# A change to a kernel

A Trainium2 kernel in raw Bass for eight cores. Each change is traced through the code before it is run; then its result is given, and at the end why.

## The inputs

From the reference program:

~~~python
D_MODEL = 1024
BATCH = 4
SEQ = 4096
DEPTH = 1
HEAD_DIM = 64
FOX_HEADS = 8
NSA_HEADS = 8
NSA_KV_GROUPS = 2
NSA_REP = NSA_HEADS // NSA_KV_GROUPS
CMP_BLOCK = 32
CMP_STRIDE = 16
CMP_HIDDEN = 256
SLC_BLOCK = 64
SLC_TOPK = 16
WINDOW = 512
Q_BLOCK = 128
REL_BUCKETS = 32
REL_MAX_DIST = 128
D_FF = 4 * D_MODEL
RMS_EPS = 1e-6
NEG_INF = -1e30
FORCED_SCORE = 1e4
SCALE = HEAD_DIM ** -0.5
FOX_W = FOX_HEADS * HEAD_DIM
NSA_W = NSA_HEADS * HEAD_DIM
KV_W = NSA_KV_GROUPS * HEAD_DIM
IN_SPLITS = (FOX_W, FOX_W, FOX_W, FOX_HEADS,
             NSA_W, KV_W, KV_W, KV_W, KV_W, KV_W, KV_W, 3 * NSA_HEADS,
             D_MODEL, D_MODEL)
IN_WIDTH = sum(IN_SPLITS)
def setup_inputs(seed: int = 0) -> dict:
    key = jax.random.key(seed)
    ks = jax.random.split(key, 20)
    def w(k, shape, fan_in):
        return jax.random.normal(k, shape, jnp.float32) * fan_in ** -0.5
    def gain(k, shape):
        return 1.0 + 0.05 * jax.random.normal(k, shape, jnp.float32)
    nrm = lambda k, shape: jax.random.normal(k, shape, jnp.float32)
    L = DEPTH
    return {
        "x": nrm(ks[0], (BATCH, SEQ, D_MODEL)),
        "rel_bias_table": 0.5 * nrm(ks[1], (REL_BUCKETS, NSA_HEADS)),
        "g_attn": gain(ks[2], (L, D_MODEL)),
        "w_in": w(ks[3], (L, D_MODEL, IN_WIDTH), D_MODEL),
        "b_forget": 3.0 + 0.5 * nrm(ks[4], (L, FOX_HEADS)),
        "cmp_pe_k": 0.5 * nrm(ks[5], (L, CMP_BLOCK, HEAD_DIM)),
        "cmp_w1_k": w(ks[6], (L, CMP_BLOCK * HEAD_DIM, CMP_HIDDEN), CMP_BLOCK * HEAD_DIM),
        "cmp_w2_k": w(ks[7], (L, CMP_HIDDEN, HEAD_DIM), CMP_HIDDEN),
        "cmp_pe_v": 0.5 * nrm(ks[8], (L, CMP_BLOCK, HEAD_DIM)),
        "cmp_w1_v": w(ks[9], (L, CMP_BLOCK * HEAD_DIM, CMP_HIDDEN), CMP_BLOCK * HEAD_DIM),
        "cmp_w2_v": w(ks[10], (L, CMP_HIDDEN, HEAD_DIM), CMP_HIDDEN),
        "w_br_fox": w(ks[11], (L, FOX_W, D_MODEL), FOX_W),
        "w_br_nsa": w(ks[12], (L, NSA_W, D_MODEL), NSA_W),
        "w_out": w(ks[13], (L, D_MODEL, D_MODEL), D_MODEL),
        "g_mlp": gain(ks[14], (L, D_MODEL)),
        "w_ff1": w(ks[15], (L, D_MODEL, D_FF), D_MODEL),
        "w_ff2": w(ks[16], (L, D_FF, D_MODEL), D_FF),
        "g_final": gain(ks[17], (D_MODEL,)),
    }
~~~

## The kernel

This version passes the check below. Parts that the changes do not touch are left out, as marked.

~~~python
import math
import contextlib
import numpy as np
import concourse.bass as bass
import concourse.mybir as mybir
from concourse.bass_utils import run_bass_kernel_spmd
F32 = mybir.dt.float32
BF16 = mybir.dt.bfloat16
ALU = mybir.AluOpType
AF = mybir.ActivationFunctionType
AX = mybir.AxisListType
SCALE = 0.125
EPS = 1e-6
BIG = 30000.0
class Sig:
    def __init__(self, nc, st, name, known, noted):
        self.sem = st.enter_context(nc.semaphore(name))
        self.n = 0
        self.known = known.get(name)
        self.noted = noted.setdefault(name, {})
    def up(self, key=None, by=1):
        self.n += by
        self.noted[key] = self.n
        return self.sem, by
    def at(self, key=None):
        return self.sem, 1 if self.known is None else self.known[key]
    def last(self):
        return self.sem, self.n
def _rel_bucket(dist):
    n = np.maximum(dist, 0)
    nf = np.maximum(n, 16).astype(np.float32)
    log_b = 16 + (np.log(nf / np.float32(16)) / np.float32(math.log(128 / 16)) * np.float32(16)).astype(np.int32)
    return np.where(n < 16, n, np.minimum(log_b, 31)).astype(np.int64)
def _onehot_dist(dist, valid):
    oh = np.zeros((32, dist.size), np.float32)
    b = _rel_bucket(dist)
    idx = np.nonzero(valid)[0]
    oh[b[idx], idx] = 1.0
    return oh
def _onehot_or_off(dist, valid):
    return np.concatenate([_onehot_dist(dist, valid), (~valid).astype(np.float32)[None, :]], axis=0)
def swap_tiles(a, par):
    if par == 0:
        return a
    v = a.reshape(*a.shape[:-1], -1, 2, 128)
    return v[..., ::-1, :].reshape(a.shape)
# ... lines 47 to 71 left out
        cur = qpos // 64
# ... lines 73 to 75 left out
        add = np.where(forced, 1e4, np.where(valid, 0.0, -1.0)).astype(np.float32)
# ... lines 77 to 82 left out
IN_SHAPES = dict(
# ... lines 84 to 92 left out
    def push(step):
        pend.append(step)
        while sum(s[0] == "pv" for s in pend) > 3:
            yield pend.pop(0)
            while pend and pend[0][0] == "fin":
                ended.add(pend[0])
                yield pend.pop(0)
    def flush():
        while pend:
            ended.add(pend[0])
            yield pend.pop(0)
# ... lines 104 to 137 left out
    def tail(g):
        while ("fin", g, "slc") not in ended:
            yield None
        yield None
        yield None
        yield ("o_tr", g)
        yield None
        yield None
        yield ("o_out", g)
        yield None
    def advance(gen, n):
        for _ in range(n):
            for step in gen:
                if step is None:
                    break
                yield step
    def drain(gen):
        for step in gen:
            if step is not None:
                yield step
    def branch(g, ph, tiles, filler, pace):
        for ti, j in enumerate(tiles):
            if ph == "fox":
                yield ("vp", g, j)
            yield ("qk", g, ph, j, ti)
            yield ("exp", g, ph, j)
            pace[1] += pace[0]
            yield from advance(filler, int(pace[1]))
            pace[1] -= int(pace[1])
            yield from push(("pv", g, ph, j, ti))
        yield from push(("fin", g, ph))
# ... lines 169 to 177 left out
        def next_steps(g=g):
            if g > 0:
                yield from tail(g - 1)
            if g < 15:
                yield from cmp_steps(g + 1)
# ... lines 183 to 197 left out
def units_of(g):
    return list(range(2 * g + 2)), [j for j in range(2 * g - 4, 2 * g + 2) if j >= 0], list(range(2 * g + 2))
FOX_COL = [(h % 2) * 512 + (h // 2) * 128 for h in range(8)]
NSA_COL = [h * 128 for h in range(8)]
def build(nc, known):
    noted = {}
    with contextlib.ExitStack() as st:
        _program(nc, st, known, noted)
    return noted
def _program(nc, st, known, noted):
    D = {k: nc.dram_tensor(k, list(v), F32, kind="ExternalInput").ap() for k, v in IN_SHAPES.items()}
    out = nc.dram_tensor("out", [2048, 1024], F32, kind="ExternalOutput").ap()
    ebs_w = nc.dram_tensor("ebs_w", [8 * 128, 1536], BF16, kind="Internal")
    ebs_s = nc.dram_tensor("ebs_s", [8 * 128, 768], BF16, kind="Internal")
    q_dram = nc.dram_tensor("q_own", [8, 128, 8, 256], BF16, kind="Internal").ap()
    h_dram = nc.dram_tensor("h_own", [8, 128, 8, 256], BF16, kind="Internal").ap()
    ARENA_BYTES = 212800
    arena = st.enter_context(nc.sbuf_tensor("arena", [128, ARENA_BYTES // 2], BF16))
    pairs = [st.enter_context(nc.psum_tensor(f"pair{i}", [128, 1024], F32)) for i in range(4)]
    class Alloc:
        def __init__(self, lo, hi):
            self.lo, self.hi, self.cur = lo, hi, lo
        def get(self, free_shape, dt):
            nel = int(np.prod(free_shape))
            nb = nel * (4 if dt == F32 else 2)
            nb = (nb + 63) // 64 * 64
            off = self.cur
            self.cur += nb
            assert self.cur <= self.hi, ("arena overflow", self.cur, self.hi)
            v = arena[:, off // 2:(off + nel * (4 if dt == F32 else 2)) // 2]
            if dt == F32:
                v = v.bitcast(F32)
            if len(free_shape) == 2:
                v = v.rearrange("p (a b) -> p a b", a=free_shape[0])
            elif len(free_shape) == 3:
                v = v.rearrange("p (a b c) -> p a b c", a=free_shape[0], b=free_shape[1])
            return v
    def bank(i, dt=F32):
        b = pairs[i // 2][:, (i % 2) * 512:(i % 2) * 512 + 512]
        return b if dt == F32 else b.bitcast(BF16)
    def sig(name):
        return Sig(nc, st, name, known, noted)
    A0 = Alloc(0, ARENA_BYTES)
    identb = A0.get([128], BF16)
# ... lines 242 to 245 left out
    EPS_AP = A0.get([1], F32)
    ONE_AP = A0.get([1], F32)
    misc_end = A0.cur
    KF = A0.get([4, 4096], BF16)
    VF = A0.get([32, 8, 65], BF16)
# ... lines 251 to 253 left out
    VS = A0.get([32, 2, 65], BF16)
    KW = A0.get([4096], BF16)
    VW = A0.get([32, 2, 65], BF16)
    NCt = A0.get([32, 8], F32)
    NCB = A0.get([17, 8], F32)
    KCc = A0.get([256], BF16)
    VCA = A0.get([2, 2, 64], BF16)
# ... lines 261 to 263 left out
    AT_ = Alloc(misc_end, misc_end + 32768)
# ... lines 265 to 273 left out
    AW = Alloc(R0, R0 + 32768)
    WKV = AW.get([8, 1800], BF16)
# ... lines 276 to 280 left out
    AA = Alloc(ebw_lo, ARENA_BYTES)
    WQ = AA.get([8, 1048], BF16)
# ... lines 283 to 285 left out
    FLOG = AA.get([32, 8], F32)
# ... lines 287 to 305 left out
    OT = Alloc(R0, ebw_lo).get([8, 2048], BF16)
    AE = Alloc(ebw_lo, ARENA_BYTES)
    EBW = AE.get([6, 8, 128], BF16)
    EBS = AE.get([3, 8, 128], BF16)
    QF = [AE.get([4, 128], BF16) for _ in range(2)]
    QA = [AE.get([8, 128], BF16) for _ in range(2)]
# ... lines 312 to 315 left out
    EV = AE.get([8, 65], F32)
# ... lines 317 to 333 left out
    PN = AE.get([128], BF16)
    vma = [AE.get([128], F32) for _ in range(2)]
    AF1 = Alloc(misc_end, R0)
    WG = AF1.get([8, 2048], BF16)
    WBF = AF1.get([4, 1024], BF16)
    WBN = AF1.get([4, 1024], BF16)
    AF1.cur = max(AF1.cur, kf_end)
    hT4 = [AF1.get([8, 512], BF16) for _ in range(2)]
# ... lines 342 to 345 left out
    f1_end = AF1.cur
    gfr = AF1.get([1024], F32)
    AFM = Alloc(ebw_lo, ARENA_BYTES)
    MT = AFM.get([8, 2048], BF16)
    WO = AFM.get([8, 1024], BF16)
    xt2 = [AFM.get([1024], F32) for _ in range(2)]
    AF2 = Alloc(misc_end, f1_end)
    ATt = AF2.get([32, 512], BF16)
    x1s = AF2.get([4, 1024], F32)
    FF1 = [AFM.get([8, 512], BF16)] + [AF2.get([8, 512], BF16) for _ in range(2)]
    h2T = AF2.get([8, 512], BF16)
    AF3 = Alloc(AF1.cur, ebw_lo)
    FF2 = [AF3.get([4, 1024], BF16) for _ in range(3)]
    xn2 = [AF3.get([1024], BF16) for _ in range(2)]
    ss2 = [AF3.get([1], F32) for _ in range(2)]
    rs2 = [AF3.get([1], F32) for _ in range(2)]
    sqr = [AF3.get([512], F32) for _ in range(2)]
    oto = [AF3.get([1024], F32) for _ in range(2)]
    CONV = {}
    conv_jobs = []
    for nm, (r_, c_) in (("wg", (1024, 2048)), ("wbf", (512, 1024)), ("wbn", (512, 1024)), ("wo", (1024, 1024)),
                         ("wf1", (1024, 4096)), ("wf2", (4096, 1024))):
        dst = nc.dram_tensor(nm + "_bf", [r_, c_], BF16, kind="Internal").ap()
# ... lines 369 to 380 left out
    xo_v = D["xo"].rearrange("(j p) n -> j p n", p=128)
    wg_v = CONV["wg"].rearrange("(c p) n -> p c n", p=128)
    wf1_v = CONV["wf1"].rearrange("(c p) n -> p c n", p=128)
    wf2_v = CONV["wf2"].rearrange("(c p) n -> p c n", p=128)
    gat_b = gat.rearrange("p (d o) -> p d o", o=1).broadcast_to([128, 8, 128])
    gml_b = gml.rearrange("p (d o) -> p d o", o=1).broadcast_to([128, 8, 128])
    ORDER = list(slot_order())
# ... lines 388 to 400 left out
    ld_wb, ld_wo, ld_gfr = sig("ld_wb"), sig("ld_wo"), sig("ld_gfr")
    ld_x2 = [sig(f"ld_x2{i}") for i in range(2)]
    ld_f1 = [sig(f"ld_f1{i}") for i in range(3)]
    ld_f2 = [sig(f"ld_f2{i}") for i in range(3)]
    st_out = [sig(f"st_out{i}") for i in range(2)]
    a_step, v_step = sig("a_step"), sig("v_step")
# ... lines 407 to 410 left out
    f_mm, g_wo, g_tr, g_f1, g_f2 = sig("f_mm"), sig("g_wo"), sig("g_tr"), sig("g_f1"), sig("g_f2")
# ... lines 412 to 414 left out
    f_ga, f_gb, g_rs, g_sq, h_sq, h_rs = sig("f_ga"), sig("f_gb"), sig("g_rs"), sig("g_sq"), sig("h_sq"), sig("h_rs")
# ... lines 416 to 420 left out
    f_t, g_x1, g_hT, g_at, h_x1, h_o = sig("f_t"), sig("g_x1"), sig("g_hT"), sig("g_at"), sig("h_x1"), sig("h_o")
    e_vpP, e_pmP, k_bf, e_onw, o_nb, f_mt, g_xn = (sig("e_vpP"), sig("e_pmP"), sig("k_bf"), sig("e_onw"), sig("o_nb"), sig("f_mt"),
                                                   sig("g_xn"))
    def fm_out(stl, n):
        return (a_fmA if n in (1, 3, 7, 9, 11, 13, 15, 16) else a_fmD).at((stl, n))
    def vp_done(g, j):
        return (e_vpD if j % 2 == 0 else e_vpP).at((g, j))
    def scores(u):
        return pairs[place[u] % 2]
    def branch_before(g, ph):
        return {"fox": (g - 1, "slc"), "win": (g, "fox"), "slc": (g, "win")}[ph]
    def sp(e):
# ... lines 433 to 493 left out
        for stl in range(2):
            for i in range(2):
                e.dma_start(out=hT4[stl][:, :, i * 256:i * 256 + 256], in_=h_dram[2 * stl + i]).then_inc(*ld_h[stl].up((stl, i), 16))
        e.wait_ge(*o_out.at(15))
        e.dma_start(out=WO[:, :, :], in_=CONV["wo"].rearrange("(c p) n -> p c n", p=128)).then_inc(*ld_wo.up("wo", 16))
        e.dma_start(out=gfr, in_=D["gfin"].partition_broadcast(128)[:, 0, :]).then_inc(*ld_gfr.up("gfr", 16))
        for j in range(2):
            e.dma_start(out=xt2[j], in_=xo_v[j]).then_inc(*ld_x2[j].up(j, 16))
        for d in range(8):
            e.dma_start(out=FF1[0][:, d, :], in_=wf1_v[:, d, 0:512]).then_inc(*ld_f1[0].up((0, d), 16))
        for stl in range(2, 4):
            e.wait_ge(*f_mm.at((stl - 2, 7, 1)))
            for i in range(2):
                e.dma_start(out=hT4[stl % 2][:, :, i * 256:i * 256 + 256], in_=h_dram[2 * stl + i]).then_inc(*ld_h[stl % 2].up((stl, i), 16))
        e.wait_ge(*f_mt.at((3, 7)))
        e.wait_ge(*f_mm.at((3, 7, 3)))
        for stl in range(4):
            for tt in range(4):
                j = stl * 4 + tt
                if j >= 2:
                    e.wait_ge(*g_x1.at((j - 2, 1)))
                    e.dma_start(out=xt2[j % 2], in_=xo_v[j]).then_inc(*ld_x2[j % 2].up(j, 16))
            for fc in range(8):
                n = stl * 8 + fc
                if n >= 3:
                    e.wait_ge(*g_f1.at((n - 3, 3)))
                if n > 0:
                    for d in range(8):
                        e.dma_start(out=FF1[n % 3][:, d, :], in_=wf1_v[:, d, fc * 512:(fc + 1) * 512]).then_inc(*ld_f1[n % 3].up((n, d), 16))
            for fc in range(8):
                n = stl * 8 + fc
                if n >= 3:
                    e.wait_ge(*g_f2.at(n - 3))
                for q4 in range(4):
                    e.dma_start(out=FF2[n % 3][:, q4, :], in_=wf2_v[:, fc * 4 + q4, :]).then_inc(*ld_f2[n % 3].up((n, q4), 16))
            for tt in range(4):
                j = stl * 4 + tt
                e.wait_ge(*h_o.at(j))
                e.dma_start(out=out[j * 128:(j + 1) * 128, :], in_=oto[j % 2]).then_inc(*st_out[j % 2].up(j, 16))
        e.wait_ge(*st_out[0].at(14))
        e.wait_ge(*st_out[1].at(15))
    def pool(e):
        e.dma_start(out=identb, in_=D["ident"][:, :]).then_inc(*ld_const.up("ident", 16))
        e.dma_start(out=mb[0], in_=D["mb0"][:, :]).then_inc(*ld_const.up("mb0", 16))
        e.dma_start(out=mb[1], in_=D["mb1"][:, :]).then_inc(*ld_const.up("mb1", 16))
# ... lines 539 to 546 left out
        for stl in range(8):
# ... lines 548 to 569 left out
        for s in ORDER:
# ... lines 571 to 601 left out
            elif kind == "fin" and s[2] == "win":
                e.wait_ge(*k_on.at((g, 1)))
                e.wait_ge(*e_fin.at((g, "win")))
                e.tensor_tensor(onw, onc[g % 2], onw, ALU.add).then_inc(*e_onw.up(g))
            elif kind == "fin" and s[2] == "slc":
                e.wait_ge(*e_fin.at((g, "slc")))
                e.wait_ge(*e_onw.at(g))
                if g > 0:
                    e.wait_ge(*o_tr.at(g - 1))
                e.tensor_tensor(onb, onw, ons, ALU.add).then_inc(*o_nb.up(g))
        for stl in range(4):
            for c in range(8):
                tsl = slice(stl * 512, (stl + 1) * 512)
                e.wait_ge(*f_t.at((stl, c, 1)))
                e.tensor_tensor(MT[:, c, tsl], t1, t2, ALU.add).then_inc(*f_mt.up((stl, c)))
        for j in range(16):
            e.wait_ge(*g_rs.at(j))
            e.tensor_scalar(xn2[j % 2], x1s[:, j % 4, :], rs2[j % 2], 1.0, ALU.mult, ALU.mult).then_inc(*g_xn.up(j))
    def act(e):
# ... lines 621 to 623 left out
        for n in range(3):
            e.wait_ge(*t_w.at(("w", n)))
            e.activation(roww[0:8, n * 512:(n + 1) * 512], bank(n + 1)[0:8, 0:512], AF.Exp).then_inc(*t_x.up(("w", n)))
        for n in range(2):
            w_ = 512 if n == 0 else 256
            e.wait_ge(*t_w.at(("s", n)))
            e.activation(rows_[0:8, n * 512:n * 512 + w_], bank(n + 4)[0:8, 0:w_], AF.Exp).then_inc(*t_x.up(("s", n)))
        for stl in range(8):
            for tt in range(4):
# ... lines 633 to 675 left out
        for s in ORDER:
# ... lines 677 to 691 left out
            elif kind == "c_exp":
# ... lines 693 to 698 left out
                for rr in range(2):
                    r = pr * 2 + rr
                    e.activation(sb[:, r, 0:ncol], bank(6 + pr)[:, rr * 256:rr * 256 + ncol], AF.Exp, scale=SCALE,
                                 accum_out=lsum[:, grp * 4 + r:grp * 4 + r + 1]).then_inc(*k_ex.up((g, grp, r)))
        for stl in range(4):
            for c in range(8):
                n = stl * 8 + c
                if n > 0:
                    e.wait_ge(*f_t.at(((n - 1) // 8, (n - 1) % 8, 1)))
                e.wait_ge(*f_mm.at((stl, c, 0)))
                e.activation(sga, bank(0)[:, 0:512], AF.Sigmoid).then_inc(*f_ga.up((stl, c)))
                e.wait_ge(*f_mm.at((stl, c, 1)))
                e.activation(sgb, bank(1)[:, 0:512], AF.Sigmoid).then_inc(*f_gb.up((stl, c)))
        for stl in range(4):
            for tt in range(4):
                j = stl * 4 + tt
                b = j % 2
                e.wait_ge(*g_x1.at((j, 1)))
                if j == 0:
                    e.wait_ge(*f_mt.at((3, 7)))
                if j >= 2:
                    e.wait_ge(*g_tr.at(j - 2))
                e.activation(xn2[b], x1s[:, tt, :], AF.Square, accum_out=ss2[b]).then_inc(*a_step.up(("g", j)))
                e.wait_ge(*a_step.at(("g", j)))
                if j >= 2:
                    e.wait_ge(*g_xn.at(j - 2))
                e.activation(rs2[b], ss2[b], AF.Ln, bias=EPS_AP, scale=1.0 / 1024).then_inc(*a_step.up(("g1", j)))
                e.wait_ge(*a_step.at(("g1", j)))
                e.activation(rs2[b], rs2[b], AF.Exp, scale=-0.5).then_inc(*g_rs.up(j))
            for ffc in range(32):
                n = stl * 32 + ffc
                e.wait_ge(*g_f1.at((n // 4, n % 4)))
                if n >= 2:
                    e.wait_ge(*g_at.at(n - 2))
                e.activation(sqr[n % 2], bank(2 + ffc % 4)[:, 0:512], AF.Square).then_inc(*g_sq.up(n))
            for tt in range(4):
                j = stl * 4 + tt
                b = j % 2
                e.wait_ge(*h_x1.at((j, 1)))
                if j >= 2:
                    e.wait_ge(*st_out[b].at(j - 2))
                e.activation(oto[b], x1s[:, tt, :], AF.Square, accum_out=ss2[b]).then_inc(*h_sq.up(j))
                e.wait_ge(*h_sq.at(j))
                e.activation(rs2[b], ss2[b], AF.Ln, bias=EPS_AP, scale=1.0 / 1024).then_inc(*a_step.up(("h1", j)))
                e.wait_ge(*a_step.at(("h1", j)))
                e.activation(rs2[b], rs2[b], AF.Exp, scale=-0.5).then_inc(*h_rs.up(j))
    def norm_act(e, j):
        b = j % 2
        e.wait_ge(*ld_x[b].at(j))
        if j >= 2:
            e.wait_ge(*a_tr.at(j - 2))
        e.activation(xns[b], xts[b], AF.Square, accum_out=sss[b]).then_inc(*a_step.up(("a0", j)))
        e.wait_ge(*a_step.at(("a0", j)))
        e.activation(rstds[b], sss[b], AF.Ln, bias=EPS_AP, scale=1.0 / 1024).then_inc(*a_step.up(("a1", j)))
        e.wait_ge(*a_step.at(("a1", j)))
        e.activation(rstds[b], rstds[b], AF.Exp, scale=-0.5).then_inc(*a_step.up(("a2", j)))
        e.wait_ge(*a_step.at(("a2", j)))
        e.activation(xns[b], xts[b], AF.Copy, scale=rstds[b]).then_inc(*a_xn.up(j))
    def mm(e, o, lhsT, rhs, first, last):
        return e.matmul(o, lhsT, rhs, start=first, stop=last, skip_group_check=True)
    def pe(e):
        def tr_a(j):
            b = j % 2
            e.wait_ge(*a_xn.at(j))
            if j > 1:
                e.wait_ge(*a_hT.at(j - 2))
            for d in range(8):
                i_ = e.transpose(bank(6 + b, BF16)[:, d * 128:(d + 1) * 128], xns[b][:, d * 128:(d + 1) * 128], identb)
            i_.then_inc(*a_tr.up(j))
# ... lines 768 to 783 left out
        for stl in range(8):
# ... lines 785 to 869 left out
        for s in ORDER:
            kind, g = s[0], s[1]
            if kind == "qk":
# ... lines 873 to 875 left out
                S = scores(u)
# ... lines 877 to 903 left out
            elif kind == "pv":
# ... lines 905 to 915 left out
                for h in range(8):
                    if ti == 0 and h % 4 == 0 and (g, ph) != (0, "fox"):
                        e.wait_ge(*e_ev.at((*branch_before(g, ph), h // 4)))
                    V = VPs[j % 4][:, h, :] if ph == "fox" else (VW if ph == "win" else VS)[:, j, h // 4, :]
# ... lines 920 to 964 left out
            elif kind == "c_pn":
                e.wait_ge(*k_top.at((g, 1)))
                e.transpose(bank(6, BF16)[:, 0:128], PN, identb).then_inc(*k_pn.up(g))
            elif kind == "o_tr":
                e.wait_ge(*o_nb.at(g))
# ... lines 970 to 977 left out
        e.wait_ge(*ld_wg[0].at("b"))
        e.wait_ge(*ld_wb.at("n"))
        for stl in range(4):
# ... lines 981 to 983 left out
            for c in range(8):
# ... lines 985 to 996 left out
                i_.then_inc(*f_mm.up((stl, c, 1)))
                e.wait_ge(*(f_t.at((*prev, 0)) if n else o_out.at(15)))
                for d in range(4):
                    i_ = mm(e, bank(2)[:, 0:512], WBF[:, d, c * 128:(c + 1) * 128], OT[:, d, tsl], d == 0, d == 3)
                i_.then_inc(*f_mm.up((stl, c, 2)))
                if n > 0:
                    e.wait_ge(*f_t.at((*prev, 1)))
                for d in range(4):
                    i_ = mm(e, bank(3)[:, 0:512], WBN[:, d, c * 128:(c + 1) * 128], OT[:, 4 + d, tsl], d == 0, d == 3)
                i_.then_inc(*f_mm.up((stl, c, 3)))
        e.wait_ge(*ld_wo.at("wo"))
        e.wait_ge(*f_t.at((3, 7, 1)))
        e.wait_ge(*f_mt.at((3, 7)))
        for stl in range(4):
            for tt in range(4):
                t0 = stl * 512 + tt * 128
                j = stl * 4 + tt
                if j >= 4:
                    e.wait_ge(*h_x1.at((j - 4, 1)))
                for half in range(2):
                    for d in range(8):
                        i_ = mm(e, bank(tt * 2 + half)[:, 0:512], MT[:, d, t0:t0 + 128], WO[:, d, half * 512:(half + 1) * 512], d == 0, d == 7)
                    i_.then_inc(*g_wo.up((j, half)))
            for tt in range(4):
                j = stl * 4 + tt
                e.wait_ge(*g_xn.at(j))
                e.wait_ge(*(g_hT.at(j - 2) if tt >= 2 else g_x1.at((stl * 4, 1))))
                for d in range(8):
                    i_ = e.transpose(bank(tt % 2, BF16)[:, d * 128:(d + 1) * 128], xn2[j % 2][:, d * 128:(d + 1) * 128], identb)
                i_.then_inc(*g_tr.up(j))
            e.wait_ge(*g_hT.at(stl * 4 + 3))
            for fc in range(8):
                n = stl * 8 + fc
                e.wait_ge(*ld_f1[n % 3].at((n, 7)))
                for q4 in range(4):
                    ffc = fc * 4 + q4
                    e.wait_ge(*(g_at.at(stl * 32 + ffc - 4) if ffc >= 4 else g_x1.at((stl * 4 + 2, 1))))
                    for d in range(8):
                        i_ = mm(e, bank(2 + ffc % 4)[:, 0:512], FF1[n % 3][:, d, q4 * 128:(q4 + 1) * 128], h2T[:, d, :], d == 0, d == 7)
                    i_.then_inc(*g_f1.up((n, q4)))
            e.wait_ge(*g_at.at(stl * 32 + 31))
            for fc in range(8):
                n = stl * 8 + fc
                e.wait_ge(*ld_f2[n % 3].at((n, 3)))
                for tt in range(4):
                    for q4 in range(4):
# ... lines 1043 to 1046 left out
                i_.then_inc(*g_f2.up(n))
    def dve(v):
# ... lines 1049 to 1060 left out
        v.tensor_scalar(BAx.rearrange("p h k -> p k h"), bank(0)[:, 0:200].rearrange("p (k h) -> p k h", k=25), 8.0, None,
                        ALU.mult).then_inc(*t_bao.up())
        v.wait_ge(*t_bao.at())
        for part in range(3):
# ... lines 1065 to 1069 left out
        def norm_dve(j):
            stl, tt = j // 4, j % 4
            v.wait_ge(*a_tr.at(j))
            if stl >= 2 and tt == 0:
                v.wait_ge(*a_fm.at((stl - 2, 16)))
                v.wait_ge(*st_h[stl % 2].at(stl - 2))
            pv = bank(6 + j % 2, BF16).rearrange("p (d t) -> p d t", d=8)
            v.tensor_tensor(hTs[stl % 2][:, :, tt * 128:(tt + 1) * 128], pv, gat_b, ALU.mult).then_inc(*a_hT.up(j))
# ... lines 1078 to 1080 left out
        for stl in range(8):
# ... lines 1082 to 1138 left out
        for s in ORDER:
# ... lines 1140 to 1246 left out
            elif kind == "c_on":
# ... lines 1248 to 1253 left out
                v.tensor_tensor(onc[g % 2][:, cs, :], bank(7)[:, 0:256].rearrange("p (h d) -> p h d", h=4),
                                coefc[:, cs].rearrange("p (h o) -> p h o", o=1).broadcast_to([128, 4, 64]), ALU.mult).then_inc(*k_on.up((g, grp)))
            elif kind == "c_pno":
                v.wait_ge(*k_pn.at(g))
# ... lines 1258 to 1264 left out
        for stl in range(4):
            for c in range(8):
                n = stl * 8 + c
                if n > 0:
                    v.wait_ge(*f_mt.at(((n - 1) // 8, (n - 1) % 8)))
                v.wait_ge(*f_ga.at((stl, c)))
                v.wait_ge(*f_mm.at((stl, c, 2)))
                v.tensor_tensor(t1, bank(2)[:, 0:512], sga, ALU.mult).then_inc(*f_t.up((stl, c, 0)))
                v.wait_ge(*f_gb.at((stl, c)))
                v.wait_ge(*f_mm.at((stl, c, 3)))
                v.tensor_tensor(t2, bank(3)[:, 0:512], sgb, ALU.mult).then_inc(*f_t.up((stl, c, 1)))
        v.wait_ge(*f_mt.at((3, 7)))
        v.wait_ge(*ld_gfr.at("gfr"))
        for stl in range(4):
            for tt in range(4):
                j = stl * 4 + tt
                v.wait_ge(*ld_x2[j % 2].at(j))
                if j >= 4:
                    v.wait_ge(*h_o.at(j - 4))
                for half in range(2):
                    hs = slice(half * 512, (half + 1) * 512)
                    v.wait_ge(*g_wo.at((j, half)))
                    v.tensor_tensor(x1s[:, tt, hs], bank(tt * 2 + half)[:, 0:512], xt2[j % 2][:, hs], ALU.add).then_inc(*g_x1.up((j, half)))
            for tt in range(4):
                j = stl * 4 + tt
                v.wait_ge(*g_tr.at(j))
                if stl > 0 and tt == 0:
                    v.wait_ge(*g_f1.at((stl * 8 - 1, 3)))
                v.tensor_tensor(h2T[:, :, tt * 128:(tt + 1) * 128], bank(tt % 2, BF16).rearrange("p (d t) -> p d t", d=8), gml_b,
                                ALU.mult).then_inc(*g_hT.up(j))
            for ffc in range(32):
                n = stl * 32 + ffc
                if ffc == 0 and stl > 0:
                    v.wait_ge(*g_f2.at(stl * 8 - 1))
                v.wait_ge(*g_sq.at(n))
                v.scalar_tensor_tensor(ATt[:, ffc, :], bank(2 + ffc % 4)[:, 0:512], 0.0, sqr[n % 2], ALU.is_gt, ALU.mult).then_inc(*g_at.up(n))
            v.wait_ge(*g_f2.at(stl * 8 + 7))
            for tt in range(4):
                j = stl * 4 + tt
                for half in range(2):
                    hs = slice(half * 512, (half + 1) * 512)
                    v.tensor_tensor(x1s[:, tt, hs], bank(tt * 2 + half)[:, 0:512], x1s[:, tt, hs], ALU.add).then_inc(*h_x1.up((j, half)))
                v.wait_ge(*h_rs.at(j))
                v.scalar_tensor_tensor(oto[j % 2], x1s[:, tt, :], rs2[j % 2], gfr, ALU.mult, ALU.mult).then_inc(*h_o.up(j))
    def forget_sums(v):
        v.wait_ge(*d_sum.at())
        tot = bank(1)[:, 0:256].rearrange("p (u w h) -> p u w h", u=16, w=2)
        cum = bank(0)[:, 0:256].rearrange("p (u w h) -> p u w h", u=16, w=2)
        nc4 = NCt.rearrange("p (u w) h -> p u w h", w=2)
        v.memset(NCB[:, 0, :], 0.0)
        v.tensor_copy(duo, tot[:, :, 0, :]).then_inc(*v_step.up("duo"))
        v.wait_ge(*v_step.at("duo"))
        v.scalar_tensor_tensor(nc4[:, :, 1, :], duo, c01[:, 0:1], cum[:, :, 1, :], ALU.mult, ALU.add)
        v.tensor_tensor(duo, duo, tot[:, :, 1, :], ALU.add).then_inc(*v_step.up("duo2"))
        v.tensor_copy(nc4[:, :, 0, :], tot[:, :, 1, :]).then_inc(*v_step.up("n0"))
        v.wait_ge(*v_step.at("n0"))
        v.scalar_tensor_tensor(nc4[:, :, 0, :], nc4[:, :, 0, :], c01[:, 1:2], cum[:, :, 0, :], ALU.mult, ALU.add).then_inc(*v_step.up("n1"))
        v.wait_ge(*v_step.at("n1"))
        for u in range(16):
            v.tensor_tensor(NCB[:, u + 1, :], NCB[:, u, :], duo[:, u, :], ALU.add).then_inc(*v_step.up(("off", u)))
            v.wait_ge(*v_step.at(("off", u)))
        for w in range(2):
            i_ = v.tensor_tensor(nc4[:, :, w, :], nc4[:, :, w, :], NCB[:, 0:16, :], ALU.add)
        i_.then_inc(*v_step.up("nc"))
# ... lines 1329 to 1361 left out
    for core in range(8):
# ... lines 1363 to 1367 left out
    for core in range(8):
# ... lines 1369 to 1371 left out
~~~

## The check

Each version is built for the chip and then run in the instruction-level simulator with its race detector on. The run must end, and the outputs must be finite and agree with the reference within bounds. A version can fail by a data race, a semaphore race, a deadlock, NaN or inf, wrong values, a read of memory that it has not written, or a refusal by the build. The simulator fills memory that was never written with NaN and refuses most reads of bytes that still belong to an earlier tile. The race detector takes semaphore waits and drains, with what follows from them, as order. Queue order serves between TensorE's matmuls and transposes, except in the row-tile case below; on another engine it does not order a compute instruction's write after an earlier compute instruction's read, whatever the distance. It also counts as data races, when nothing orders them, two engines on one PSUM bank and 32-partition quadrant, reads included; two matmuls from different row tiles of one tiling mode into one bank and quadrant; and two Pool instructions in which different Q7 cores both read or both write the same 16 partitions, the cores being counted from each operand's start partition. A wait on an engine's compute instruction covers its earlier compute instructions. Most reads of SBUF or PSUM bytes last written under another tensor's name are refused, padding included.

## Change 1, to the kernel above

~~~diff
--- before.py
+++ after.py
@@ -337,7 +337,9 @@
     WG = AF1.get([8, 2048], BF16)
     WBF = AF1.get([4, 1024], BF16)
     WBN = AF1.get([4, 1024], BF16)
+    x1_0 = AF1.get([4, 1024], F32)
     AF1.cur = max(AF1.cur, kf_end)
+    hT4_lo = AF1.cur
     hT4 = [AF1.get([8, 512], BF16) for _ in range(2)]
     sga = AF1.get([512], F32)
     sgb = AF1.get([512], F32)
@@ -345,22 +347,27 @@
     t2 = AF1.get([512], F32)
     f1_end = AF1.cur
     gfr = AF1.get([1024], F32)
+    h2_0 = AF1.get([8, 512], BF16)
+    xn2 = [AF1.get([1024], BF16) for _ in range(2)]
+    ss2 = [AF1.get([1], F32) for _ in range(2)]
+    rs2 = [AF1.get([1], F32) for _ in range(2)]
     AFM = Alloc(ebw_lo, ARENA_BYTES)
     MT = AFM.get([8, 2048], BF16)
     WO = AFM.get([8, 1024], BF16)
     xt2 = [AFM.get([1024], F32) for _ in range(2)]
-    AF2 = Alloc(misc_end, f1_end)
+    AF2 = Alloc(misc_end, misc_end + 49152)
     ATt = AF2.get([32, 512], BF16)
-    x1s = AF2.get([4, 1024], F32)
     FF1 = [AFM.get([8, 512], BF16)] + [AF2.get([8, 512], BF16) for _ in range(2)]
-    h2T = AF2.get([8, 512], BF16)
+    AF4 = Alloc(hT4_lo, f1_end)
+    x1s = [x1_0, AF4.get([4, 1024], F32)]
+    h2T = [h2_0, AF4.get([8, 512], BF16)]
     AF3 = Alloc(AF1.cur, ebw_lo)
     FF2 = [AF3.get([4, 1024], BF16) for _ in range(3)]
-    xn2 = [AF3.get([1024], BF16) for _ in range(2)]
-    ss2 = [AF3.get([1], F32) for _ in range(2)]
-    rs2 = [AF3.get([1], F32) for _ in range(2)]
+    ss3 = [AF3.get([1], F32) for _ in range(2)]
+    rs3 = [AF3.get([1], F32) for _ in range(2)]
     sqr = [AF3.get([512], F32) for _ in range(2)]
     oto = [AF3.get([1024], F32) for _ in range(2)]
+    ENDS = (1, 2, 3, 0)
     CONV = {}
     conv_jobs = []
     for nm, (r_, c_) in (("wg", (1024, 2048)), ("wbf", (512, 1024)), ("wbn", (512, 1024)), ("wo", (1024, 1024)),
@@ -501,36 +508,50 @@
             e.dma_start(out=xt2[j], in_=xo_v[j]).then_inc(*ld_x2[j].up(j, 16))
         for d in range(8):
             e.dma_start(out=FF1[0][:, d, :], in_=wf1_v[:, d, 0:512]).then_inc(*ld_f1[0].up((0, d), 16))
+        def load_x(j):
+            e.wait_ge(*g_x1.at((j - 2, 1)))
+            e.dma_start(out=xt2[j % 2], in_=xo_v[j]).then_inc(*ld_x2[j % 2].up(j, 16))
+        def load_f1(n):
+            for d in range(8):
+                e.dma_start(out=FF1[n % 3][:, d, :], in_=wf1_v[:, d, (n % 8) * 512:(n % 8 + 1) * 512]).then_inc(*ld_f1[n % 3].up((n, d), 16))
+        def load_f2(n):
+            if n >= 3:
+                e.wait_ge(*g_f2.at(n - 3))
+            for q4 in range(4):
+                e.dma_start(out=FF2[n % 3][:, q4, :], in_=wf2_v[:, (n % 8) * 4 + q4, :]).then_inc(*ld_f2[n % 3].up((n, q4), 16))
+        def store(j):
+            e.wait_ge(*h_o.at(j))
+            e.dma_start(out=out[j * 128:(j + 1) * 128, :], in_=oto[j % 2]).then_inc(*st_out[j % 2].up(j, 16))
         for stl in range(2, 4):
             e.wait_ge(*f_mm.at((stl - 2, 7, 1)))
             for i in range(2):
                 e.dma_start(out=hT4[stl % 2][:, :, i * 256:i * 256 + 256], in_=h_dram[2 * stl + i]).then_inc(*ld_h[stl % 2].up((stl, i), 16))
-        e.wait_ge(*f_mt.at((3, 7)))
+            if stl == 2:
+                for j in range(2, 6):
+                    load_x(j)
         e.wait_ge(*f_mm.at((3, 7, 3)))
+        for n in range(1, 3):
+            load_f1(n)
         for stl in range(4):
-            for tt in range(4):
-                j = stl * 4 + tt
-                if j >= 2:
-                    e.wait_ge(*g_x1.at((j - 2, 1)))
-                    e.dma_start(out=xt2[j % 2], in_=xo_v[j]).then_inc(*ld_x2[j % 2].up(j, 16))
+            for fc in range(2, 8):
+                n = stl * 8 + fc
+                if fc > 2:
+                    e.wait_ge(*g_f1.at((n - 3, 3)))
+                    load_f1(n)
+                if fc == 3 and stl > 0:
+                    for tt in ENDS:
+                        store((stl - 1) * 4 + tt)
+                if 4 <= fc < 8 and stl < 3 and stl * 4 + fc + 2 < 16:
+                    load_x(stl * 4 + fc + 2)
             for fc in range(8):
                 n = stl * 8 + fc
-                if n >= 3:
-                    e.wait_ge(*g_f1.at((n - 3, 3)))
-                if n > 0:
-                    for d in range(8):
-                        e.dma_start(out=FF1[n % 3][:, d, :], in_=wf1_v[:, d, fc * 512:(fc + 1) * 512]).then_inc(*ld_f1[n % 3].up((n, d), 16))
-            for fc in range(8):
-                n = stl * 8 + fc
-                if n >= 3:
-                    e.wait_ge(*g_f2.at(n - 3))
-                for q4 in range(4):
-                    e.dma_start(out=FF2[n % 3][:, q4, :], in_=wf2_v[:, fc * 4 + q4, :]).then_inc(*ld_f2[n % 3].up((n, q4), 16))
-            for tt in range(4):
-                j = stl * 4 + tt
-                e.wait_ge(*h_o.at(j))
-                e.dma_start(out=out[j * 128:(j + 1) * 128, :], in_=oto[j % 2]).then_inc(*st_out[j % 2].up(j, 16))
-        e.wait_ge(*st_out[0].at(14))
+                load_f2(n)
+                if fc < 3 and stl < 3:
+                    e.wait_ge(*g_f1.at((n + 5, 3)))
+                    load_f1(n + 8)
+        for tt in ENDS:
+            store(12 + tt)
+        e.wait_ge(*st_out[0].at(12))
         e.wait_ge(*st_out[1].at(15))
     def pool(e):
         e.dma_start(out=identb, in_=D["ident"][:, :]).then_inc(*ld_const.up("ident", 16))
@@ -609,14 +630,18 @@
                 if g > 0:
                     e.wait_ge(*o_tr.at(g - 1))
                 e.tensor_tensor(onb, onw, ons, ALU.add).then_inc(*o_nb.up(g))
+        def scaled(j):
+            e.wait_ge(*g_rs.at(j))
+            e.tensor_scalar(xn2[j % 2], x1s[j // 4 % 2][:, j % 4, :], rs2[j % 2], 1.0, ALU.mult, ALU.mult).then_inc(*g_xn.up(j))
         for stl in range(4):
             for c in range(8):
                 tsl = slice(stl * 512, (stl + 1) * 512)
                 e.wait_ge(*f_t.at((stl, c, 1)))
                 e.tensor_tensor(MT[:, c, tsl], t1, t2, ALU.add).then_inc(*f_mt.up((stl, c)))
-        for j in range(16):
-            e.wait_ge(*g_rs.at(j))
-            e.tensor_scalar(xn2[j % 2], x1s[:, j % 4, :], rs2[j % 2], 1.0, ALU.mult, ALU.mult).then_inc(*g_xn.up(j))
+                if stl == 1 and c % 2 == 1:
+                    scaled(c // 2)
+        for j in range(4, 16):
+            scaled(j)
     def act(e):
         e.wait_ge(*v_init.at("eps"))
         norm_act(e, 0)
@@ -709,39 +734,48 @@
                 e.activation(sga, bank(0)[:, 0:512], AF.Sigmoid).then_inc(*f_ga.up((stl, c)))
                 e.wait_ge(*f_mm.at((stl, c, 1)))
                 e.activation(sgb, bank(1)[:, 0:512], AF.Sigmoid).then_inc(*f_gb.up((stl, c)))
+                if stl == 1 and c % 2 == 1:
+                    norm_mlp(e, c // 2)
         for stl in range(4):
-            for tt in range(4):
-                j = stl * 4 + tt
-                b = j % 2
-                e.wait_ge(*g_x1.at((j, 1)))
-                if j == 0:
-                    e.wait_ge(*f_mt.at((3, 7)))
-                if j >= 2:
-                    e.wait_ge(*g_tr.at(j - 2))
-                e.activation(xn2[b], x1s[:, tt, :], AF.Square, accum_out=ss2[b]).then_inc(*a_step.up(("g", j)))
-                e.wait_ge(*a_step.at(("g", j)))
-                if j >= 2:
-                    e.wait_ge(*g_xn.at(j - 2))
-                e.activation(rs2[b], ss2[b], AF.Ln, bias=EPS_AP, scale=1.0 / 1024).then_inc(*a_step.up(("g1", j)))
-                e.wait_ge(*a_step.at(("g1", j)))
-                e.activation(rs2[b], rs2[b], AF.Exp, scale=-0.5).then_inc(*g_rs.up(j))
             for ffc in range(32):
                 n = stl * 32 + ffc
                 e.wait_ge(*g_f1.at((n // 4, n % 4)))
                 if n >= 2:
                     e.wait_ge(*g_at.at(n - 2))
                 e.activation(sqr[n % 2], bank(2 + ffc % 4)[:, 0:512], AF.Square).then_inc(*g_sq.up(n))
-            for tt in range(4):
-                j = stl * 4 + tt
-                b = j % 2
-                e.wait_ge(*h_x1.at((j, 1)))
-                if j >= 2:
-                    e.wait_ge(*st_out[b].at(j - 2))
-                e.activation(oto[b], x1s[:, tt, :], AF.Square, accum_out=ss2[b]).then_inc(*h_sq.up(j))
-                e.wait_ge(*h_sq.at(j))
-                e.activation(rs2[b], ss2[b], AF.Ln, bias=EPS_AP, scale=1.0 / 1024).then_inc(*a_step.up(("h1", j)))
-                e.wait_ge(*a_step.at(("h1", j)))
-                e.activation(rs2[b], rs2[b], AF.Exp, scale=-0.5).then_inc(*h_rs.up(j))
+                if ffc < 4 and stl > 0:
+                    norm_out(e, (stl - 1) * 4 + ENDS[ffc])
+                if stl < 3 and ffc % 4 == 0 and 4 <= ffc < 20:
+                    norm_mlp(e, (stl + 1) * 4 + ffc // 4 - 1)
+        for tt in ENDS:
+            norm_out(e, 12 + tt)
+    def norm_mlp(e, j):
+        b = j % 2
+        e.wait_ge(*g_x1.at((j, 1)))
+        if j >= 2:
+            e.wait_ge(*g_tr.at(j - 2))
+        e.activation(xn2[b], x1s[j // 4 % 2][:, j % 4, :], AF.Square, accum_out=ss2[b]).then_inc(*a_step.up(("g", j)))
+        e.wait_ge(*a_step.at(("g", j)))
+        if j >= 2:
+            e.wait_ge(*g_xn.at(j - 2))
+        e.activation(rs2[b], ss2[b], AF.Ln, bias=EPS_AP, scale=1.0 / 1024).then_inc(*a_step.up(("g1", j)))
+        e.wait_ge(*a_step.at(("g1", j)))
+        e.activation(rs2[b], rs2[b], AF.Exp, scale=-0.5).then_inc(*g_rs.up(j))
+    def norm_out(e, j):
+        b = j % 2
+        e.wait_ge(*h_x1.at((j, 1)))
+        if j >= 4:
+            e.wait_ge(*st_out[b].at(out_before(j)))
+        elif j in (3, 0):
+            e.wait_ge(*st_out[b].at(out_before(j)))
+        e.activation(oto[b], x1s[j // 4 % 2][:, j % 4, :], AF.Square, accum_out=ss3[b]).then_inc(*h_sq.up(j))
+        e.wait_ge(*h_sq.at(j))
+        e.activation(rs3[b], ss3[b], AF.Ln, bias=EPS_AP, scale=1.0 / 1024).then_inc(*a_step.up(("h1", j)))
+        e.wait_ge(*a_step.at(("h1", j)))
+        e.activation(rs3[b], rs3[b], AF.Exp, scale=-0.5).then_inc(*h_rs.up(j))
+    def out_before(j):
+        stl, tt = j // 4, j % 4
+        return {1: stl * 4 - 1, 2: stl * 4 - 4, 3: stl * 4 + 1, 0: stl * 4 + 2}[tt]
     def norm_act(e, j):
         b = j % 2
         e.wait_ge(*ld_x[b].at(j))
@@ -975,6 +1009,16 @@
                 for c in range(4):
                     i_ = e.transpose(bank(6, BF16)[:, 512 + c * 128:512 + (c + 1) * 128], onb2[:, c * 128:(c + 1) * 128], identb)
                 i_.then_inc(*o_tr.up(g))
+        def project(j, b):
+            for half in range(2):
+                for d in range(8):
+                    i_ = mm(e, bank(b + half)[:, 0:512], MT[:, d, j * 128:(j + 1) * 128], WO[:, d, half * 512:(half + 1) * 512], d == 0, d == 7)
+                i_.then_inc(*g_wo.up((j, half)))
+        def tr_g(j, b):
+            e.wait_ge(*g_xn.at(j))
+            for d in range(8):
+                i_ = e.transpose(bank(b, BF16)[:, d * 128:(d + 1) * 128], xn2[j % 2][:, d * 128:(d + 1) * 128], identb)
+            i_.then_inc(*g_tr.up(j))
         e.wait_ge(*ld_wg[0].at("b"))
         e.wait_ge(*ld_wb.at("n"))
         for stl in range(4):
@@ -1004,47 +1048,68 @@
                 for d in range(4):
                     i_ = mm(e, bank(3)[:, 0:512], WBN[:, d, c * 128:(c + 1) * 128], OT[:, 4 + d, tsl], d == 0, d == 3)
                 i_.then_inc(*f_mm.up((stl, c, 3)))
-        e.wait_ge(*ld_wo.at("wo"))
-        e.wait_ge(*f_t.at((3, 7, 1)))
+                if stl == 1 and c % 2 == 0:
+                    if c == 0:
+                        e.wait_ge(*ld_wo.at("wo"))
+                        e.wait_ge(*f_mt.at((0, 7)))
+                    else:
+                        e.wait_ge(*g_x1.at((c // 2 - 1, 1)))
+                    project(c // 2, 4)
+                    if c > 0:
+                        tr_g(c // 2 - 1, 6 + (c // 2 - 1) % 2)
+                elif (stl, c) == (2, 0):
+                    tr_g(3, 7)
         e.wait_ge(*f_mt.at((3, 7)))
         for stl in range(4):
-            for tt in range(4):
-                t0 = stl * 512 + tt * 128
-                j = stl * 4 + tt
-                if j >= 4:
-                    e.wait_ge(*h_x1.at((j - 4, 1)))
-                for half in range(2):
-                    for d in range(8):
-                        i_ = mm(e, bank(tt * 2 + half)[:, 0:512], MT[:, d, t0:t0 + 128], WO[:, d, half * 512:(half + 1) * 512], d == 0, d == 7)
-                    i_.then_inc(*g_wo.up((j, half)))
-            for tt in range(4):
-                j = stl * 4 + tt
-                e.wait_ge(*g_xn.at(j))
-                e.wait_ge(*(g_hT.at(j - 2) if tt >= 2 else g_x1.at((stl * 4, 1))))
-                for d in range(8):
-                    i_ = e.transpose(bank(tt % 2, BF16)[:, d * 128:(d + 1) * 128], xn2[j % 2][:, d * 128:(d + 1) * 128], identb)
-                i_.then_inc(*g_tr.up(j))
             e.wait_ge(*g_hT.at(stl * 4 + 3))
             for fc in range(8):
                 n = stl * 8 + fc
                 e.wait_ge(*ld_f1[n % 3].at((n, 7)))
                 for q4 in range(4):
                     ffc = fc * 4 + q4
-                    e.wait_ge(*(g_at.at(stl * 32 + ffc - 4) if ffc >= 4 else g_x1.at((stl * 4 + 2, 1))))
+                    if ffc >= 4:
+                        e.wait_ge(*g_at.at(stl * 32 + ffc - 4))
+                    elif stl > 0:
+                        e.wait_ge(*h_x1.at((stl * 4 - 3 + ffc // 2, ffc % 2)))
+                    elif ffc < 2:
+                        e.wait_ge(*f_t.at((3, 7, ffc)))
                     for d in range(8):
-                        i_ = mm(e, bank(2 + ffc % 4)[:, 0:512], FF1[n % 3][:, d, q4 * 128:(q4 + 1) * 128], h2T[:, d, :], d == 0, d == 7)
+                        i_ = mm(e, bank(2 + ffc % 4)[:, 0:512], FF1[n % 3][:, d, q4 * 128:(q4 + 1) * 128], h2T[stl % 2][:, d, :], d == 0, d == 7)
                     i_.then_inc(*g_f1.up((n, q4)))
-            e.wait_ge(*g_at.at(stl * 32 + 31))
+                j = (stl + 1) * 4 + fc
+                if stl < 3 and fc < 4:
+                    if fc > 0:
+                        e.wait_ge(*g_x1.at((j - 1, 1)))
+                    elif stl > 0:
+                        e.wait_ge(*h_x1.at((stl * 4 - 1, 1)))
+                    project(j, 6)
+                if stl < 3 and 1 <= fc < 5:
+                    if fc > 2:
+                        e.wait_ge(*g_hT.at(j - 3))
+                    elif stl > 0:
+                        e.wait_ge(*h_x1.at((stl * 4 - 4, 1)))
+                    tr_g(j - 1, (fc - 1) % 2)
+            if stl < 3:
+                e.wait_ge(*g_hT.at(stl * 4 + 7))
+            elif stl == 3:
+                e.wait_ge(*h_x1.at((8, 1)))
+                e.wait_ge(*h_x1.at((11, 1)))
             for fc in range(8):
                 n = stl * 8 + fc
                 e.wait_ge(*ld_f2[n % 3].at((n, 3)))
-                for tt in range(4):
+                e.wait_ge(*g_at.at(stl * 32 + fc * 4 + 3))
+                for tt in ((0, 3, 1, 2) if fc < 7 else ENDS):
+                    if fc == 0 and tt in (1, 2):
+                        e.wait_ge(*g_at.at(stl * 32 + 27 + 2 * tt))
                     for q4 in range(4):
                         ffc = fc * 4 + q4
                         for half in range(2):
                             i_ = mm(e, bank(tt * 2 + half)[:, 0:512], ATt[:, ffc, tt * 128:(tt + 1) * 128],
                                     FF2[n % 3][:, q4, half * 512:(half + 1) * 512], ffc == 0, ffc == 31)
-                i_.then_inc(*g_f2.up(n))
+                    if fc == 7:
+                        i_.then_inc(*g_f2.up(n if tt == 0 else ("tile", stl, tt)))
+                if fc < 7:
+                    i_.then_inc(*g_f2.up(n))
     def dve(v):
         v.memset(EPS_AP, EPS)
         v.memset(ONE_AP, 1.0).then_inc(*v_init.up("eps"))
@@ -1262,6 +1327,27 @@
             elif kind == "o_out":
                 v.wait_ge(*o_tr.at(g))
                 v.tensor_copy(OT[:, :, g * 128:(g + 1) * 128], bank(6, BF16)[:, 0:1024].rearrange("p (c t) -> p c t", c=8)).then_inc(*o_out.up(g))
+        def add_x(j, b):
+            v.wait_ge(*ld_x2[j % 2].at(j))
+            if j >= 8:
+                v.wait_ge(*h_o.at(j - 8))
+            for half in range(2):
+                hs = slice(half * 512, (half + 1) * 512)
+                v.wait_ge(*g_wo.at((j, half)))
+                v.tensor_tensor(x1s[j // 4 % 2][:, j % 4, hs], bank(b + half)[:, 0:512], xt2[j % 2][:, hs], ALU.add).then_inc(*g_x1.up((j, half)))
+        def turned(j, b):
+            v.wait_ge(*g_tr.at(j))
+            v.tensor_tensor(h2T[j // 4 % 2][:, :, j % 4 * 128:(j % 4 + 1) * 128], bank(b, BF16).rearrange("p (d t) -> p d t", d=8), gml_b,
+                            ALU.mult).then_inc(*g_hT.up(j))
+        def add_mlp(j):
+            x1 = x1s[j // 4 % 2][:, j % 4, :]
+            v.wait_ge(*g_f2.at(j // 4 * 8 + 7 if j % 4 == 0 else ("tile", j // 4, j % 4)))
+            for half in range(2):
+                hs = slice(half * 512, (half + 1) * 512)
+                v.tensor_tensor(x1[:, hs], bank(j % 4 * 2 + half)[:, 0:512], x1[:, hs], ALU.add).then_inc(*h_x1.up((j, half)))
+        def finished(j):
+            v.wait_ge(*h_rs.at(j))
+            v.scalar_tensor_tensor(oto[j % 2], x1s[j // 4 % 2][:, j % 4, :], rs3[j % 2], gfr, ALU.mult, ALU.mult).then_inc(*h_o.up(j))
         for stl in range(4):
             for c in range(8):
                 n = stl * 8 + c
@@ -1273,39 +1359,30 @@
                 v.wait_ge(*f_gb.at((stl, c)))
                 v.wait_ge(*f_mm.at((stl, c, 3)))
                 v.tensor_tensor(t2, bank(3)[:, 0:512], sgb, ALU.mult).then_inc(*f_t.up((stl, c, 1)))
+                if stl == 1 and c % 2 == 0:
+                    add_x(c // 2, 4)
+                if stl == 1 and c % 2 == 1 and c > 1:
+                    turned(c // 2 - 1, 6 + (c // 2 - 1) % 2)
+                if (stl, c) == (2, 1):
+                    turned(3, 7)
         v.wait_ge(*f_mt.at((3, 7)))
         v.wait_ge(*ld_gfr.at("gfr"))
         for stl in range(4):
-            for tt in range(4):
-                j = stl * 4 + tt
-                v.wait_ge(*ld_x2[j % 2].at(j))
-                if j >= 4:
-                    v.wait_ge(*h_o.at(j - 4))
-                for half in range(2):
-                    hs = slice(half * 512, (half + 1) * 512)
-                    v.wait_ge(*g_wo.at((j, half)))
-                    v.tensor_tensor(x1s[:, tt, hs], bank(tt * 2 + half)[:, 0:512], xt2[j % 2][:, hs], ALU.add).then_inc(*g_x1.up((j, half)))
-            for tt in range(4):
-                j = stl * 4 + tt
-                v.wait_ge(*g_tr.at(j))
-                if stl > 0 and tt == 0:
-                    v.wait_ge(*g_f1.at((stl * 8 - 1, 3)))
-                v.tensor_tensor(h2T[:, :, tt * 128:(tt + 1) * 128], bank(tt % 2, BF16).rearrange("p (d t) -> p d t", d=8), gml_b,
-                                ALU.mult).then_inc(*g_hT.up(j))
             for ffc in range(32):
                 n = stl * 32 + ffc
-                if ffc == 0 and stl > 0:
-                    v.wait_ge(*g_f2.at(stl * 8 - 1))
                 v.wait_ge(*g_sq.at(n))
                 v.scalar_tensor_tensor(ATt[:, ffc, :], bank(2 + ffc % 4)[:, 0:512], 0.0, sqr[n % 2], ALU.is_gt, ALU.mult).then_inc(*g_at.up(n))
-            v.wait_ge(*g_f2.at(stl * 8 + 7))
-            for tt in range(4):
-                j = stl * 4 + tt
-                for half in range(2):
-                    hs = slice(half * 512, (half + 1) * 512)
-                    v.tensor_tensor(x1s[:, tt, hs], bank(tt * 2 + half)[:, 0:512], x1s[:, tt, hs], ALU.add).then_inc(*h_x1.up((j, half)))
-                v.wait_ge(*h_rs.at(j))
-                v.scalar_tensor_tensor(oto[j % 2], x1s[:, tt, :], rs2[j % 2], gfr, ALU.mult, ALU.mult).then_inc(*h_o.up(j))
+                if ffc < 4 and stl > 0:
+                    finished((stl - 1) * 4 + ENDS[ffc])
+                fc = ffc // 4
+                if stl < 3 and ffc % 4 == 3 and fc < 4:
+                    add_x((stl + 1) * 4 + fc, 6)
+                if stl < 3 and ffc % 4 == 0 and 2 <= fc < 6:
+                    turned((stl + 1) * 4 + fc - 2, fc % 2)
+            for tt in ENDS:
+                add_mlp(stl * 4 + tt)
+        for tt in ENDS:
+            finished(12 + tt)
     def forget_sums(v):
         v.wait_ge(*d_sum.at())
         tot = bank(1)[:, 0:256].rearrange("p (u w h) -> p u w h", u=16, w=2)
~~~

### Trace

1. The diff, hunk by hunk.
 - Arena: `x1_0` after WBN; `h2_0`, `xn2`, `ss2`, `rs2` after `gfr`; AF2 is cut to ATt plus FF1[1] and FF1[2]; AF4 lays `x1s[1]` and `h2T[1]` over hT4, sga, sgb, t1, t2; `ss3`, `rs3`, `ENDS` are new.
 - SP: `load_x`, `load_f1`, `load_f2`, `store`, and a new order.
 - Pool: `scaled(0..3)` move into gate pass stl 1.
 - ACT: `norm_mlp` and `norm_out` are interleaved.
 - PE: `project` and `tr_g` are interleaved; the FF2 tile order changes; g_f2 gains ("tile", stl, tt) increments.
 - DVE: `add_x`, `turned`, `add_mlp`, `finished`.

2. Space. AF2: 32768 + 8192 + 8192 = 49152, exactly its limit, over WG, WBF and WBN. AF4: hT4 16384 + four × 2048 = 24576, against x1s[1] 16384 + h2T[1] 8192 = 24576, also exact. AF1 after f1_end gains 8192 + 4096 + 256 bytes and must stay below R0. AF3 loses 4096 bytes of xn2, so its end moves up by 8448 from these moves. `x1_0` ends at misc_end + 65536; KF plus VF end at misc_end + 66048, so it costs nothing if kf_end is there. The lines that set kf_end and R0 are left out, so the total cannot be formed.

3. Do the new early buffers collide with the attention output? OT starts at R0 and is read by the gate matmuls until f_mm(3,7,3). `xn2`, `ss2`, `rs2` and `h2_0` are now in AF1, whose limit is R0. FF2, sqr and oto lie in AF3; the FF2 loads follow SP's `e.wait_ge(*f_mm.at((3, 7, 3)))`, and sqr is first written after g_f1(0,0), later in PE's order. No collision.

4. Gate pass stl 1, first trips. At (1,0) PE waits ld_wo and f_mt(0,7), then project(0,4) reads MT columns 0..127, covered by stl 0's f_mt. DVE's `add_x(0, 4)` follows t2 of (1,0). ACT's norm_mlp(0) follows f_gb(1,1), and Pool's scaled(0) follows f_mt(1,1). PE at (1,2) waits g_x1(0,1), which frees banks 4 and 5, issues project(1), then tr_g(0,6), which waits g_xn(0). DVE's turned(0,6) at (1,3) waits g_tr(0). No engine waits on an instruction behind its own: DVE's add_x(1) needs project(1), which PE issues before tr_g(0).

5. Last trips. project(3) at (1,6) waits g_x1(2,1), then tr_g(2,6) rewrites bank 6. Has turned(0,6) read it by then? DVE ran it at (1,3), before add_x(2) at (1,4), so g_x1(2,1) covers it. tr_g(3,7) at (2,0) comes after f_t(1,7,0), later than turned(1,7) at (1,5). norm_mlp(3) waits g_tr(1) and g_xn(1) before rewriting xn2[1] and rs2[1]. Initially, bank 6 was freed by o_out(15), which PE waits for at n = 0.

6. x loads in the gate pass. xt2[0] for j = 2 is reloaded after g_x1(0,1). SP issues hT4 for stl 2 before load_x(2..5), so PE at (2,0) is fed. load_x(5) waits g_x1(3,1) from DVE at (1,6), which does not need stl 3's hT4. This chain cannot lock.

7. Overlays. FF1[1] and FF1[2] replace WBF and WBN after f_mm(3,7,3). x1s[1] over hT4 is first written by add_x(4), which waits g_wo(4,·), behind every gate matmul on PE. h2T[1] over sga..t2 is first written by turned(4), and DVE has already waited f_mt(3,7), Pool's last read of t1 and t2. All bytes read are rewritten first.

8. FF1 phase, stl 0. Banks 2 and 3 wait f_t(3,7,0) and f_t(3,7,1); 4 and 5 were read by add_x(3), earlier on DVE than turned(3), covered by g_hT(3). project(4,6) after fc 0 uses 6 and 7, freed by the same wait. tr_g(4,0) after fc 1 uses bank 0, whose sigmoid read precedes f_mt(3,7). tr_g(6,0) after fc 3 waits g_hT(4), and tr_g(7,1) waits g_hT(5).

9. Is there a lock across fc? DVE adds x after ffc 3, 7, 11, 15; ACT norms tiles 4..7 at ffc 4, 8, 12, 16; tr_g runs after fc 1, 2, 3, 4; turned runs at ffc 8, 12, 16, 20. ACT at ffc 16 needs g_f1(4,0), issued before tr_g(7). SP's load_x(6) waits g_f1(1,3) and g_x1(4,1), both earlier than add_x(6). All dependencies point backwards.

10. FF1 and FF2 slots. load_f1(8) goes to slot 2 after g_f1(5,3), (9) to 0 after g_f1(6,3), (10) to 1 after g_f1(7,3); then n = 11 follows g_f1(8,3). Each is the slot's last reader. load_f2(n) waits g_f2(n−3); key n for fc 7 is incremented at tt = 0, the last of ENDS, so it covers the block.

11. FF2 phase banks. For stl < 3, g_hT(stl*4+7) covers turned in 0 and 1 and add_x in 6 and 7. For stl 3, h_x1(8,1) and h_x1(11,1) cover those. With order 0, 3, 1, 2 at fc 0, tile 1 waits g_at 29 (banks 2, 3) and tile 2 waits 31 (banks 4, 5). ATt is covered by `g_at.at(stl * 32 + fc * 4 + 3)`. Each bank holds one accumulation group, which fits the zero-region rule on the Trainium skill's "PSUM — Partial Sum Buffer" page. add_mlp waits the tile's own increment; ATt's rewrite in the next stl follows tile 0's.

12. Next stl. Banks 2..5 wait h_x1 of tiles 1 and 2 by half; project waits tile 3; tr_g waits tile 0. add_mlp reads x1s that DVE wrote; the "VectorE: DVE Perf Modes" page says queue order alone is not enough, but g_f2 returns through PE's g_x1 and g_hT waits. add_x(8) waits h_o(0) over x1s[0].

13. Stores. out_before gives 1→previous 3, 2→previous 0, 3→1, 0→2, the true predecessors on each oto half. norm_out(3) in stl 1 waits st_out(1); SP reaches store(1) after g_f1(8,3), which PE produces without g_at. rs3 reuse follows st_out, then h_o. Final waits at 12 and 15 are the last store of each semaphore; no later DMA increment is in flight at any such wait.

14. Weighing. No printed race or cycle was found. The riskiest new access is the bank 6 rewrite by tr_g(2,6), closed by `e.wait_ge(*g_x1.at((c // 2 - 1, 1)))`. What stays open is space below R0, set in left-out lines. A pass is the forecast, with a space refusal next.

Verdict before the run: it passes the check (chance of passing: 80 in 100).

### Result

The version passed the check. It also gave the right result on a Trainium2 chip.

## Why change 1 passed

A near version failed with a data race:

~~~text
RaceCondition: Single-core race (core 0)
WRITE(arena) without proper synchronization with prior op READ(arena) which is DVE instruction #1487, but this WRITE is only synchronized with DVE instructions through #1483.
[cut]
~~~

From that version to this one:

~~~diff
--- before.py
+++ after.py
@@ -1330,4 +1330,6 @@
         def add_x(j, b):
             v.wait_ge(*ld_x2[j % 2].at(j))
+            if j >= 8:
+                v.wait_ge(*h_o.at(j - 8))
             for half in range(2):
                 hs = slice(half * 512, (half + 1) * 512)
~~~

The tightest new reuse is `add_x(8, 6)`, which overwrites tile 0 of `x1s[0]`. In the DVE loop at stl 1, ffc 3, `finished(0)` reads that tile and `add_x(8, 6)` comes directly after it. The added lines `if j >= 8:` / `v.wait_ge(*h_o.at(j - 8))` make the write wait for `finished(0)` itself.

The check's stated rule decides: on an engine other than TensorE, queue order does not order a compute instruction's write after an earlier compute instruction's read. So adjacency on DVE gives no order.

The near version lacks only this wait. Its message names an arena WRITE against a READ by DVE #1487, with order only through #1483. This fits `add_x(8, 6)`'s first half against `finished(0)`; `add_x(12, 6)` against `finished(4)` repeats the same pattern one `stl` later and lacks the same wait. The code gives the same distance: `finished(0)` waits `h_rs(0)`, ACT's `norm_out(0)` waits `st_out` for tile 2, and that store waits `h_o(2)`. Order therefore reaches `finished(2)`. Counting computing instructions, `finished(2)`, ffc 2, `finished(3)`, ffc 3, `finished(0)` run from 1483 to 1487.

The kernel before the change had the same guard at a shorter distance, `v.wait_ge(*h_o.at(j - 4))`, since its single `x1s` was reused every four tiles. The near version on a chip: not run.

The trace in hindsight. The forecast was right. Step 12 decided it with "add_x(8) waits h_o(0) over x1s[0]", the access and the line that the near version shows to matter. It gave that a single clause, and step 14 named the bank 6 rewrite by `tr_g(2,6)` as riskiest; that access is also closed, by the line quoted there.

Step 2 rested on left-out lines for `kf_end` and `R0`. The pass settles that doubt: the build found room for AF1 below its limit and for AF3's later end (8448 bytes later if `x1_0` ends below `kf_end`, which is not printed).

To carry over. When a buffer becomes double-buffered and its refill moves next to the old tile's last reader on VectorE, check that the refill waits on that reader's own semaphore at the new distance (here `j - 8`); under this check's stated rule, standing later in the queue does not order the write.
